# A change to a kernel

A Trainium2 kernel in Tile. Each change is traced through the code before it is run; then its result is given, and at the end why.

## The inputs

From the reference program:

~~~python
D_MODEL = 1024
BATCH = 1
SEQ = 256
DEPTH = 2
GLA_HEADS = 4
GLA_DK = 64
GLA_DV = 128
GLA_RANK = 16
GLA_TAU = 16.0
GLA_CHUNK = 64
DIFF_HEADS = 4
DIFF_DH = 64
DIFF_DV = 2 * DIFF_DH
Q_BLOCK = 128
A_QK = GLA_HEADS * GLA_DK
A_V = GLA_HEADS * GLA_DV
B_QK = DIFF_HEADS * 2 * DIFF_DH
B_V = DIFF_HEADS * DIFF_DV
EVEN_IN = 2 * A_QK + 2 * A_V + GLA_RANK + 2 * B_QK + B_V
EVEN_MIX = A_V + B_V
DIL_PATTERNS = ((128, 1), (512, 4), (2048, 16))
DIL_GROUPS = 3
DIL_HEADS = 4
DIL_DH = 128
ODD_IN = DIL_GROUPS * 3 * DIL_HEADS * DIL_DH
ODD_MIX = DIL_HEADS * DIL_DH
D_FF = 2816
CONV_W = 3
EPS = 1e-6
N_EVEN = (DEPTH + 1) // 2
N_ODD = DEPTH // 2
HEAD_DIM = 64
D_MIX = D_MODEL
DN_HEADS = 6
DN_WIDTH = DN_HEADS * HEAD_DIM
FX_HEADS = 6
FX_WIDTH = FX_HEADS * HEAD_DIM
POOL_GROUPS = 4
POOL_WIDTH = D_MIX - DN_WIDTH - FX_WIDTH
POOL_GROUP_DIM = POOL_WIDTH // POOL_GROUPS
POOL_WINDOWS = (2, 4, 8, 16)
CONV_WIDTH = 4
DN_CHUNK = 64
FX_BLOCK = 128
N_EXPERTS = 8
TOP_K = 2
def setup_inputs(seed=0):
    out = dict(first_inputs(seed))
    for name, value in second_inputs(seed + 1).items():
        if name != "x":
            out[name + "_2"] = value
    return out
def setup_inputs(seed=0):
    import zlib
    import numpy as np
    out = dict(_drawn_inputs(seed))
    spreads = {}
    factors = {'ev_gla_gain': 4.326,
     'ev_dq_gain': 3.449,
     'ev_dk_gain': 3.798,
     'ev_lq1': 3.946,
     'ev_lk1': 8.0,
     'ev_diff_gain': 3.469,
     'od_q_gain': 8.0,
     'od_k_gain': 8.0,
     'ffn_conv_b': 4.644,
     'dn_onorm_2': 4.983,
     'fx_qnorm_2': 7.998,
     'fx_knorm_2': 8.0,
     'ev_lk2': 3.254,
     'pool_scale_2': 4.501,
     'norm2_2': 3.708}
    for name, (base, spread) in spreads.items():
        noise = np.random.default_rng([zlib.crc32(name.encode()), seed]).standard_normal(out[name].shape)
        drawn = base * np.exp(spread * noise) if base else spread * noise
        out[name] = __import__('jax').numpy.asarray(drawn.astype(out[name].dtype))
    for name, factor in factors.items():
        out[name] = (out[name] * factor).astype(out[name].dtype)
    return out
~~~

## The kernel

This version passes the check below. Parts that the changes do not touch are left out, as marked.

~~~python
import numpy as np
import concourse.bass as bass
import concourse.tile as tile
from concourse import mybir
F32 = mybir.dt.float32
F32R = mybir.dt.float32r
BF16 = mybir.dt.bfloat16
I32 = mybir.dt.int32
AF = mybir.ActivationFunctionType
OP = mybir.AluOpType
AX = mybir.AxisListType.X
P = 128
S = 256
D = 1024
KT = D // P
DFF = 2816
FT = DFF // P
NE = 8
DE = 1536
EPS = 1e-6
NEG = -1e30
RAW_BUFS = 3
W_BUFS = 5
# ... lines 24 to 27 left out
MAN = {mybir.EngineType.PE}
TMP_BUFS = 3
MORE = {"mo": (0, 0), "f": (0, 4), "sw": (0, 4), "ev": (1, 1), "od": (1, 1)}
MP = 800
BK = 16
NB = P // BK
BLK = P * BK + BK
TH = P * P + P
# ... lines 36 to 42 stand in the diff
def rows_b(v):
    return np.repeat(v.reshape(1, -1), P, axis=0)
def units_cols(w, kper, c):
    k, n = w.shape
    kt = k // P
    a = w.reshape(kt // kper, kper, P, n // c, c).transpose(3, 0, 2, 1, 4)
    return np.ascontiguousarray(a).reshape(n // c * (kt // kper), P, kper * c)
# ... lines 50 to 54 left out
def tables(i):
    parts, out = [], {}
    def add(name, a, group):
        PRM[group, name] = (sum(p.shape[1] for p in parts), a.shape[1])
        parts.append(np.asarray(a, np.float32))
# ... lines 60 to 64 left out
    neg = lambda keep: np.where(keep, 0.0, NEG)
    two = lambda v: np.concatenate([v, v]).reshape(P, 1)
    tok = np.arange(S)
    add("ident", np.eye(P), "com")
# ... lines 69 to 96 left out
    qc, qb, kc, kb = (np.zeros((P, 6)) for _ in range(4))
# ... lines 98 to 111 left out
    for g, w in enumerate((2, 4, 8, 16)):
# ... lines 113 to 139 left out
    add("rtr", np.ascontiguousarray(i["router_2"][0].reshape(KT, P, NE).transpose(1, 0, 2)).reshape(P, -1), "mo")
    n = np.arange(NE)
    add("low8", rows_b(np.stack([n[None, :] < n[:, None]] * 2).astype(np.float32)), "mo")
    add("tri", np.concatenate([p < j, np.ones((P, P))], 1), "mo")
    add("slot", rows_b(np.arange(2 * CAP + P)), "mo")
    done("mo")
    return {"tab_" + k: v for k, v in out.items()}
HY = dict(dz=1152, da=1536, fq=1548, fk=1932, fv=2316, ff=2700, px=2706)
EV = dict(aq=0, ak=256, av=512, ag=1024, ar=1536, bq=1552, bk=2064, bv=2576)
def pack(i):
    gains = [i[n][l] for n, l in (("norm_mix", 0), ("norm_ffn", 0), ("norm_mix", 1), ("norm_ffn", 1), ("norm1_2", 0),
                                  ("norm2_2", 0), ("norm1_2", 1), ("norm2_2", 1))]
    a = {**tables(i), "gains": np.ascontiguousarray(np.stack([cols_t(g) for g in gains], 1)), "x": np.ascontiguousarray(i["x"].reshape(2, P, D))}
# ... lines 153 to 157 left out
    a["ev_o"] = units_cols(i["ev_w_out"][0], 2, D)
    for l in range(2):
        a[f"up{l}"] = units_cols(
            np.ascontiguousarray(i["ffn_w_up"][l].reshape(D, 2, FT, P).transpose(0, 2, 1, 3)).reshape(D, -1), 8, 256)
        a[f"dn{l}"] = units_cols(i["ffn_w_down"][l], 2, D)
    a["od_b"] = units_cols(i["od_w_in"][0], 4, 512)
    a["od_o"] = units_cols(i["od_w_out"][0], 2, D)
    for l in range(2):
        w = i["w_in_2"][l]
        small = np.zeros((D, P), np.float32)
# ... lines 168 to 173 left out
        a[f"hy_o{l}"] = units_cols(i["w_out_2"][l], 2, D)
    pair = lambda g, u, n: units_cols(
        np.ascontiguousarray(np.stack([g.reshape(D, n, P), u.reshape(D, n, P)], 2)).reshape(D, -1), 8, 256)
    a["fg_u"] = pair(i["ffn_gate_2"][0], i["ffn_up_2"][0], FT)
    a["fg_d"] = units_cols(i["ffn_down_2"][0], 2, D)
    g, u = (i[f"moe_{n}_2"][0] for n in ("gate", "up"))
    a["mo_h"] = np.concatenate([units_cols(np.ascontiguousarray(w[0, :, :512]), 4, 512) for w in (g, u)])
# ... lines 181 to 186 stand in the diff
    nc = tc.nc
    V, T, A, G = nc.vector, nc.tensor, nc.scalar, nc.gpsimd
    on = lambda s: stages is None or s in stages
    from contextlib import ExitStack
    from functools import partial
    with ExitStack() as es:
        pool = lambda name, **k: es.enter_context(tc.tile_pool(name=name, bufs=1, **k))
# ... lines 194 to 196 left out
        def ps(tag="sm", dt=F32):
            return pp.tile([P, 512], dt, tag=tag, name=tag, bufs=4)
# ... lines 199 to 204 left out
        def pr(name, lo=0, n=None):
            g = "com" if ("com", name) in PRM else tabs["now"]
            o, w = PRM[g, name]
            return tabs[g][:, o + lo : o + (w if n is None else lo + n)]
        x = cp.tile([P, 2, D], F32, name="x")
        nc.sync.dma_start(x[:, 0], a["x"][0])
        gains = cp.tile([P, 8, KT], F32, name="gains")
        nc.scalar.dma_start(gains, a["gains"])
        table_load(cp, "com")
        ident = pr("ident")
# ... lines 215 to 217 left out
        V.tensor_copy(identb, ident)
# ... lines 219 to 221 left out
        def after(inst, prev):
            if prev is not None:
                tc.add_manual_dep(
                    inst.ins, prev.name,
                    mybir.DependencyInfo(mybir.DependencyClass.NoSync, mybir.DependencyReason.DATA),
                    reason="order of the activation tables")
# ... lines 228 to 233 left out
        def wbuf(tag, n, dt, bufs):
            sp, extra, at = more_bufs.get(tag, (None, 0, 0))
            more_bufs[tag] = (sp, extra, (at + 1) % (bufs + extra))
            if at < bufs:
                return wp.tile([P, n], dt, tag=tag, name=tag, bufs=bufs)
            return sp.tile([P, n], dt, tag=tag, name=tag, bufs=extra)
        def more_weights(sp, raw, w):
            for tag, n in (("raw", raw), ("wh", w), ("wl", w)):
                more_bufs[tag] = (sp, n, 0)
        def wload(src, k, c):
            n = k * c
            raw = wbuf("raw", 2048, F32, RAW_BUFS)
            nc.sync.dma_start(raw[:, :n], src)
            w = []
            for i in range(0, n, n // 2):
                wh, wl = wbuf("wh", 1024, F32R, W_BUFS), wbuf("wl", 1024, F32R, W_BUFS)
                r, h, m = raw[:, i : i + n // 2], wh[:, : n // 2], wl[:, : n // 2]
                A.copy(h, r)
# ... lines 252 to 255 left out
        def mm3(o, lh, ll, rh, rl, first, last):
# ... lines 257 to 259 left out
        def split(oh, ol, src):
            A.copy(oh, src)
            V.tensor_sub(ol, src, oh.bitcast(F32))
# ... lines 263 to 284 left out
        def norm_turn(t, tag):
# ... lines 286 to 290 left out
            for n in range(2):
                p = ps(tag)
                for k in range(4):
                    kk = 4 * n + k
# ... lines 295 to 298 left out
        def proj_steps(src, u, hT, c=512):
            o = [ps("pj") for _ in range(2)]
            for hf in range(2):
                w = wload(src[u + hf], 4, c)
                for t in range(2):
                    s = slice(t * P, (t + 1) * P)
                    for k in range(4):
                        kk = hf * 4 + k
# ... lines 307 to 334 left out
        def head_pairs(src, tag):
# ... lines 336 to 338 left out
            for t in range(2):
                ts_ = slice(t * P, (t + 1) * P)
                for f in range(2):
                    q = o[f][:, t * S : (t + 1) * S]
                    for k in range(KT):
                        for i, (j, v) in enumerate(((0, 0), (0, 1), (1, 0))):
                            T.matmul(q, hT[j][:, k, ts_], w[f][k][v], start=t + k + i == 0, stop=k == KT - 1 and i == 2,
                                     skip_group_check=True)
# ... lines 347 to 351 left out
            p = ps("pj")
# ... lines 353 to 356 left out
        def ending(rows, acc, tag, more, head, late=False):
# ... lines 358 to 370 left out
        class Out:
            def __init__(self, src, units, m, more):
                self.src, self.units, self.m, self.more = src, units, m, more
                self.acc = None
                self.w = []
            def begin(self):
                if self.acc is None:
                    self.acc = [[ps("pj") for _ in range(2)] for _ in range(2)]
# ... lines 379 to 399 left out
        def group_rstd(sp, p, g, n, name, mean=True, i=0):
# ... lines 401 to 407 left out
        def grp(ap, g):
            return ap.rearrange("p (g n) -> p g n", g=g)
# ... lines 410 to 417 left out
        def rest(*gens):
            for g in gens:
                for _ in g:
                    pass
# ... lines 422 to 525 left out
                        po[t] = ps("pj")
# ... lines 527 to 550 left out
                at = sp.tile([P, 4, P], F32, name="at")
# ... lines 552 to 555 left out
                    p = ps("pj")
# ... lines 557 to 562 left out
                        p = ps("pj")
# ... lines 564 to 586 left out
                            p = ps("pj")
# ... lines 588 to 596 left out
                            p = ps("pj")
# ... lines 598 to 685 left out
                def up(f):
                    w = wload(a[f"up{l}"][f], 8, 256)
                    p = ps("pj")
                    for g in range(2):
                        proj_feat(p[:, g * S : (g + 1) * S], w, g, hT)
                    return p
# ... lines 692 to 801 left out
        def hybrid(l, more, head, next_head):
            hT = nrm["h"]
            with ExitStack() as s_:
# ... lines 805 to 815 left out
                    p = ps("pj")
# ... lines 817 to 876 left out
                    mult = sp.tile([P, 2], F32, name="mult")
# ... lines 878 to 971 left out
                    back = scratch.tile([12 * NB * BK * BK], F32, name="back", tag="back")
# ... lines 973 to 1004 left out
                def inverse(t, g):
                    if t:
                        lev = xp.tile([P, 1536], F32, tag=("xTh", "xTl")[g], name="lev", bufs=2)
                        at = {"U": 0, "Am": 384, "Tt": 768, "Q": 1152}
# ... lines 1009 to 1024 left out
                    for s in (16, 32):
                        Tt, Q = lt("Tt"), lt("Q")
                        pt, pq = ps(), ps()
                        for i in range(3):
                            T.matmul(pq[:, i * P : (i + 1) * P], Am[:, i], U[:, i], start=i == 0, stop=True,
                                     skip_group_check=True)
# ... lines 1031 to 1036 left out
                        for i in range(3):
                            T.matmul(pu[:, i * P : (i + 1) * P], Tt[:, i], Q[:, i], start=i == 0, stop=True,
                                     skip_group_check=True)
# ... lines 1040 to 1051 left out
                    for i in range(3):
                        T.matmul(pz[:, i * n : (i + 1) * n], AT[:, i], Y[:, i, :n], start=i == 0, stop=True,
                                 skip_group_check=True)
# ... lines 1055 to 1057 left out
                    for i in range(3):
                        T.matmul(pu[:, i * n : (i + 1) * n], U[:, i], Z[:, i, :n], start=i == 0, stop=True,
                                 skip_group_check=True)
# ... lines 1061 to 1067 left out
                def side_pool():
                    for f in range(2):
# ... lines 1070 to 1075 left out
                        for k in range(2 * f + 2):
                            nx = sp.tile([P, 16 + S], F32, tag="tmp", name="nx", bufs=TMP_BUFS)
                            sh = 1 << k
                            lo = slice(64, P) if k == 2 * f + 1 else slice(0, P)
# ... lines 1080 to 1084 left out
                        y = sp.tile([P, S], F32, tag="py", name="y", bufs=2)
# ... lines 1086 to 1092 left out
                    p = ps("pj")
# ... lines 1094 to 1112 left out
                            p = ps("pj")
# ... lines 1114 to 1126 left out
                        po = ps("pj")
                        for h0 in range(0, 6, 2):
                            s = ps("pj")
# ... lines 1130 to 1144 left out
                            pt = ps("pj")
# ... lines 1146 to 1161 left out
                k0 = chain(keys(0, 0), keys(0, 1), values(0), values(1))
                k1 = chain(keys(1, 0), keys(1, 1))
# ... lines 1164 to 1176 left out
                def state():
# ... lines 1178 to 1184 left out
                    for e in range(2):
                        A.copy(st[half(e), e:6:2], b6(pk[half(e), :384])[:, e::2])
                    V.tensor_copy(wT, grp(pw_[:, :384], 3))
                    yield
                    pv = ps()
                    for f in range(3):
                        T.matmul(pv[:, f * P : (f + 1) * P], wT[:, f], flat(st[:, 2 * f : 2 * f + 2]), start=f == 0,
                                 stop=True, skip_group_check=True)
                    V.tensor_sub(u1, uw1[:, 0], b6(pv[:, :384]))
                    yield
                def dn_out(t):
# ... lines 1196 to 1198 left out
                    for h in range(6):
                        q = po[:, h * 64 : (h + 1) * 64]
                        T.matmul(q, qkT[:, t, h], vn[:, h], start=h == 0, stop=t == 0, skip_group_check=True)
                        if t:
                            T.matmul(q, qd[:, h // 2], st[:, h], start=False, stop=True, skip_group_check=True)
# ... lines 1204 to 1211 left out
                    for f in range(3):
                        T.transpose(p[:, f * P : (f + 1) * P], od[:, f * P : (f + 1) * P], ident)
                    split(mh[:, 0:3, ts_], ml[:, 0:3, ts_], grp(p[:, :384], 3))
                    yield
                out_ = Out(a[f"hy_o{l}"], (2, 3, 1, 0), (mh, ml), more)
                body = out_.body()
                weave([chain(state(), dn_out(1)), dn_out(0)], [body])
                rest(body)
                rest(out_.first_tile())
                return out_.second_tile(next_head)
        def swiglu(more, head, next_head):
            hT = nrm["h"]
            with tc.tile_pool(name="swi", bufs=1) as sp:
                more_weights(sp, *MORE["sw"])
                acc = [[ps() for _ in range(2)] for _ in range(2)]
                def one(f):
                    w = wload(a["fg_u"][f], 8, 256)
                    p = ps("pj")
# ... lines 1230 to 1232 left out
                def mid(f, p):
                    u = sp.tile([P, S], F32, tag="u", name="u", bufs=3)
                    si = A.activation(u, p[:, :S], AF.Silu)
# ... lines 1236 to 1239 left out
                    split(ph[:, 0], pl[:, 0], u)
                    return ph, pl
                return up_down(one, mid, a["fg_d"], acc, more, sp, head, next_head)
        def moe(more, head, next_head):
            hT = nrm["h"]
            with tc.tile_pool(name="moe", bufs=1) as sp:
                table_load(sp, "mo")
                more_weights(sp, *MORE["mo"])
                xh = xp.tile([P, 2, D], F32R, tag="xTh", name="xh", bufs=2)
                xl = xp.tile([P, 2, D], F32R, tag="xTl", name="xl", bufs=2)
                for t in range(2):
                    split_gain([(xh[:, t], xl[:, t], x[:, t], nrm["r", t])])
                slots = pr("slot")
                pos = sp.tile([P, 2, NE], F32, name="pos")
                gates = sp.tile([P, 2, NE], F32, name="gates")
                sel = sp.tile([P, 2, NE], F32, name="sel")
# ... lines 1256 to 1261 stand in the diff
                rl = sp.tile([P, KT, NE], F32R, name="rl")
                split(rh, rl, grp(pr("rtr"), KT))
                def router():
                    p = ps()
                    for k in range(KT):
                        mm3(p[:NE, :S], rh[:, k], rl[:, k], hT[0][:, k], hT[1][:, k], k == 0, k == KT - 1)
                    lgT = sp.tile([NE, S], F32, name="lgT")
                    V.tensor_copy(lgT, p[:NE, :S])
                    yield
                    p = ps()
                    for t in range(2):
                        T.transpose(p[:, t * NE : (t + 1) * NE], lgT[:, t * P : (t + 1) * P], ident[:NE, :NE])
                    V.tensor_copy(lg, grp(p[:, : 2 * NE], 2))
                    sq = lambda name: sp.tile([P, 2, NE, NE], F32, tag="sq8", name=name, bufs=2)
                    d, r = sq("d"), sq("r")
                    V.tensor_tensor(d, lg.unsqueeze(2).to_broadcast([P, 2, NE, NE]),
                                    lg.unsqueeze(3).to_broadcast([P, 2, NE, NE]), op=OP.subtract)
                    low = pr("low8").rearrange("p (t i j) -> p t i j", t=2, i=NE)
                    V.scalar_tensor_tensor(r, d, 0.0, low, op0=OP.is_ge, op1=OP.mult)
                    V.scalar_tensor_tensor(r, d, 0.0, r, op0=OP.is_gt, op1=OP.max)
                    rank = sp.tile([P, 2, NE], F32, name="rank")
                    V.reduce_sum(rank, r, axis=AX)
                    V.tensor_scalar(selb, rank, 2.0, None, op0=OP.is_lt)
                    yield
                    p = ps()
                    T.matmul(p[:, :NE], trib[:, 0], selb[:, 0], start=True, stop=True, skip_group_check=True)
                    for t in range(2):
                        T.matmul(p[:, NE : 2 * NE], trib[:, 1 - t], selb[:, t], start=False, stop=t == 1,
                                 skip_group_check=True)
                    for t in range(2):
                        T.matmul(p[:, 2 * NE : 3 * NE], trib[:, 1], selb[:, t], start=False, stop=t == 1,
                                 skip_group_check=True)
                    V.tensor_scalar(sel, rank, 2.0, None, op0=OP.is_lt)
                    V.tensor_copy(pos, grp(p[:, : 2 * NE], 2))
# ... lines 1296 to 1301 stand in the diff
                    col = [sp.tile([P, 2], F32, name=f"col{i}") for i in range(2)]
                    V.reduce_max(col[0], lg, axis=AX)
                    V.tensor_sub(pb, lg, bc(col[0], NE))
                    A.activation(pb, pb, AF.Exp)
                    V.reduce_sum(col[1], pb, axis=AX)
                    V.reciprocal(col[1], col[1])
                    V.tensor_mul(pb, pb, bc(col[1], NE))
                    V.tensor_mul(pb, pb, sel)
                    V.reduce_sum(col[0], pb, axis=AX)
                    V.reciprocal(col[0], col[0])
                    V.tensor_mul(gates, pb, bc(col[0], NE))
                def first_up(mid):
                    o = {}
                    o[0, 0], o[0, 1] = yield from head
                    w = [wload(a["mo_h"][2 + half], 4, 512) for half in range(2)]
                    for t in range(2):
                        o[1, t] = ps("pj")
                        ts_ = slice(t * P, (t + 1) * P)
                        for half in range(2):
                            for k in range(4):
                                kk = half * 4 + k
                                mm3(o[1, t], hT[0][:, kk, ts_], hT[1][:, kk, ts_], *w[half][k], kk == 0, kk == KT - 1)
                            yield
                    uh = sp.tile([P, 2, 512], F32R, tag="yh", name="uh", bufs=1)
                    ul = sp.tile([P, 2, 512], F32R, tag="yl", name="ul", bufs=1)
                    for t in range(2):
                        u = sp.tile([P, 512], F32, tag="u", name="u", bufs=3)
                        last_silu[0] = A.activation(u, o[0, t], AF.Silu).ins
# ... lines 1330 to 1503 stand in the diff
                 partial(head_rows, a["hy_b1"], 0, 384), partial(head_rows, a["mo_h"], 0, 512), None]
        todo = [i for i in range(len(steps)) if on(i)]
        nrm["at"] = todo[0]
        norm_scale(0)
        norm_turn(0, "sm")
        head = heads[todo[0]]("pj")
        next(head)
# ... lines 1511 to 1519 left out
def kernel(**inputs):
    import concourse.bacc as bacc
    from concourse.bass_utils import run_bass_kernel_spmd
    arrays = pack({k: np.asarray(v) for k, v in inputs.items()})
    nc = bacc.Bacc("TRN2", target_bir_lowering=False, num_devices=1)
    aps = {n: nc.dram_tensor(f"in_{n}", v.shape, mybir.dt.from_np(v.dtype), kind="ExternalInput").ap()
           for n, v in arrays.items()}
    out = nc.dram_tensor("out_x", (2, P, D), F32, kind="ExternalOutput").ap()
    with tile.TileContext(nc, schedule_with_timeline_sim=True) as tc:
        build(tc, aps, out)
    r = run_bass_kernel_spmd(nc, [{f"in_{n}": v for n, v in arrays.items()}], core_ids=[0])
    return r.results[0]["out_x"].reshape(1, S, D)
~~~

## The check

Each version is built for the chip and then run in the instruction-level simulator with its race detector on. The run must end, and the outputs must be finite and agree with the reference within bounds. A version can fail by a data race, a semaphore race, a deadlock, NaN or inf, wrong values, a read of memory that it has not written, or a refusal by the build. The simulator fills memory that was never written with NaN and refuses most reads of bytes that still belong to an earlier tile. Tile gives a tile its slot at its first write; tiles of one tag take their slots in the order in which the code first writes them, while other ready work may be reordered; a deadlock over slots is found when the kernel is built. The race detector takes semaphore waits and drains, with what follows from them, as order. Queue order serves between TensorE's matmuls and transposes, except in the row-tile case below; on another engine it does not order a compute instruction's write after an earlier compute instruction's read, whatever the distance. It also counts as data races, when nothing orders them, two engines on one PSUM bank and 32-partition quadrant, reads included; two matmuls from different row tiles of one tiling mode into one bank and quadrant; and two Pool instructions in which different Q7 cores both read or both write the same 16 partitions, the cores being counted from each operand's start partition. A wait on an engine's compute instruction covers its earlier compute instructions. Most reads of SBUF or PSUM bytes last written under another tensor's name are refused, padding included.

## Change 1, to the kernel above

~~~diff
--- before.py
+++ after.py
@@ -36,7 +36,8 @@
 C32 = 32
 NT = 3
 CAP = C32 * NT
-MW_BUFS = 8
+UP_SLOTS = 9
+DN_SLOTS = 16
 Q = D // 4
 def cols_t(v):
     return np.ascontiguousarray(v.reshape(-1, P).T)
@@ -181,6 +182,43 @@
     a["mo_u"] = np.ascontiguousarray(np.stack([g, u], 1).reshape(NE, 2, KT, P, DE).transpose(0, 2, 1, 3, 4)).reshape(-1, P, DE)
     a["mo_d"] = np.ascontiguousarray(i["moe_down_2"][0]).reshape(-1, P, D)
     return a
+class Hand:
+    def __init__(self):
+        self.ops, self.count, self.wrote, self.read = [], {}, {}, {}
+    def op(self, eng, go, reads=(), writes=(), load=None):
+        waits = {}
+        def need(at, read=False):
+            if at[0] != eng or read and eng != "PE":
+                waits[at[0]] = max(waits.get(at[0], 0), at[1])
+        for r in reads:
+            if r in self.wrote:
+                need(self.wrote[r], True)
+        for w in writes:
+            for at in self.read.get(w) or ([self.wrote[w]] if w in self.wrote else []):
+                need(at)
+        lane, n = (load, 16) if load else (eng, 1)
+        self.count[lane] = self.count.get(lane, 0) + n
+        at = (lane, self.count[lane])
+        for r in reads:
+            self.read.setdefault(r, []).append(at)
+        for w in writes:
+            self.wrote[w], self.read[w] = at, []
+        self.ops.append((eng, waits, go, lane, n))
+    def emit(self, nc, engines, last):
+        sems = {lane: nc.alloc_semaphore("hand" + "".join(str(c) for c in lane if c not in " (),'")) if isinstance(lane, str)
+                else nc.alloc_semaphore("hand_" + "_".join(map(str, lane))) for lane in self.count}
+        for name, e in engines:
+            seen = {}
+            for eng, waits, go, lane, n in self.ops:
+                if eng == name:
+                    for w, v in waits.items():
+                        if v > seen.get(w, 0):
+                            e.wait_ge(sems[w], v)
+                            seen[w] = v
+                    go().then_inc(sems[lane], n)
+            if name == "SP":
+                for lane in last:
+                    e.wait_ge(sems[lane], self.count[lane])
 class Ctx:
     pass
 def build(tc, a, out, stages=None):
@@ -1256,6 +1294,7 @@
                 selb = sp.tile([P, 2, NE], BF16, name="selb")
                 lg = sp.tile([P, 2, NE], F32, name="lg")
                 mosti = sp.tile([P, 1], I32, name="mosti")
+                manyi = sp.tile([P, NE], I32, name="manyi")
                 trib = sp.tile([P, 2, P], BF16, name="trib")
                 V.tensor_copy(trib, grp(pr("tri"), 2))
                 rh = sp.tile([P, KT, NE], F32R, name="rh")
@@ -1296,6 +1335,7 @@
                     most = sp.tile([P, 1], F32, name="most")
                     V.reduce_max(most, p[:, 2 * NE : 3 * NE], axis=AX)
                     V.tensor_copy(mosti, most)
+                    V.tensor_copy(manyi, p[:, 2 * NE : 3 * NE])
                     yield
                 def shares():
                     pb = sp.tile([P, 2, NE], F32, name="pb")
@@ -1330,174 +1370,264 @@
                         V.tensor_mul(u, u, o[1, t])
                         split(uh[:, t], ul[:, t], u)
                     mid[0] = (uh, ul)
-                banks = {}
-                def bank(kind):
-                    b, at = banks[kind]
-                    banks[kind] = (b, (at + 1) % len(b))
-                    return b[at]
-                def experts(base, mid):
-                    oh = sp.tile([P, 2, NE, P], F32R, tag="oh", name="oh")
-                    def places(e):
-                        for t in range(2):
-                            V.tensor_scalar(oh[:, t, e], slots[:, base : base + P], pos[:, t, e : e + 1],
-                                            sel[:, t, e : e + 1], op0=OP.is_equal, op1=OP.mult)
-                    first = (0, 3, NE - 3)
-                    for e in range(3):
-                        places(e)
-                    made, turned, back = {}, {}, {}
-                    def gather(e):
+                first = (0, 3, NE - 3)
+                nk = DE // P
+                H = 2 * Q
+                oh = sp.tile([P, 2, NE, P], F32R, name="oh")
+                uTs = [sp.tile([P, nk, CAP], F32, name=f"uT{i}") for i in range(2)]
+                ohTs = [sp.tile([P, 2, P], F32R, name=f"ohT{i}") for i in range(2)]
+                y = sp.tile([P, D], F32, name="y")
+                class Experts:
+                    def __init__(self, base, mid, op):
+                        self.base, self.mid, self.op, self.many = base, mid, op, None
+                        self.at = {"up": 0, "dn": 0, "us": 0, "u": 0, "d": 0}
+                        self.made, self.where = {}, {}
+                        self.order, self.busy = [("u", 0, j) for j in range(UP_SLOTS)], set()
+                    def more(self):
+                        d, u = [("d", 0, j) for j in range(nk)], [("u", 0, j) for j in range(UP_SLOTS, 2 * KT)]
+                        self.order, d = self.order + d[:4], d[4:]
+                        while u or d:
+                            self.order += u[:1] + d[:1]
+                            u, d = u[1:], d[1:]
+                        for e in range(1, NE):
+                            self.order += [("u", e, j) for j in range(2 * KT)]
+                            if e > 1:
+                                self.order += [("d", e - 1, j) for j in range(nk)]
+                        self.order += [("d", NE - 1, j) for j in range(nk)]
+                        self.feed()
+                    def ring(self, name, n):
+                        i = self.at[name]
+                        self.at[name] = (i + 1) % n
+                        return i
+                    def bank(self, kind):
+                        return ("up", self.ring("up", 6)) if kind == "up" else ("dn", self.ring("dn", 2))
+                    def feed(self):
+                        while self.order:
+                            kind, e, j = self.order[0]
+                            slot = (kind, self.at[kind])
+                            if slot in self.busy:
+                                return
+                            self.order.pop(0)
+                            self.ring(kind, UP_SLOTS if kind == "u" else DN_SLOTS)
+                            self.busy.add(slot)
+                            self.where[kind, e, j] = slot
+                            if kind == "u":
+                                lo = 512 if e in self.mid else 0
+                                dst, src = ups[slot[1]][:, : 2 * (DE - lo) // 2], a["mo_u"][e * KT * 2 + j][:, lo:]
+                            else:
+                                dst, src = dns[slot[1]], a["mo_d"][e * nk + j]
+                            self.op("SP", lambda dst=dst, src=src: nc.sync.dma_start(dst, src), (), [slot], load=slot)
+                    def used(self, slots):
+                        self.busy -= set(slots)
+                        self.feed()
+                    def third(self, e, go):
+                        if self.many is None:
+                            return go()
+                        with T.If(self.many[e] > 2 * C32):
+                            go()
+                    def places(self):
+                        for e in range(NE):
+                            for t in range(2):
+                                V.tensor_scalar(oh[:, t, e], slots[:, self.base : self.base + P], pos[:, t, e : e + 1],
+                                                sel[:, t, e : e + 1], op0=OP.is_equal, op1=OP.mult)
+                    def gather(self, e):
                         for k0 in range(0, KT, 2):
                             for k in (k0, k0 + 1):
-                                p = bank("up")[:, : 3 * CAP]
-                                for n, (t, part) in enumerate((t, part) for t in range(2) for part in (xh, xl)):
-                                    T.matmul(p, part[:, t, k * P : (k + 1) * P], oh[:, t, e : e + 3, :CAP], start=n == 0, stop=n == 3)
+                                b = self.bank("up")
+                                p = banks[b][:, : 3 * CAP]
+                                def go(k=k, p=p):
+                                    for n, (t, part) in enumerate((t, part) for t in range(2) for part in (xh, xl)):
+                                        i = T.matmul(p, part[:, t, k * P : (k + 1) * P], oh[:, t, e : e + 3, :CAP], start=n == 0, stop=n == 3)
+                                    return i
+                                self.op("PE", go, (), [b])
                                 o, g = xg[k // 4][:, k % 4], nrm["g"][:, k : k + 1]
-                                A.activation(o, grp(p, 3), AF.Copy, scale=g) if k % 2 else V.tensor_scalar_mul(o, grp(p, 3), g)
+                                if k % 2:
+                                    self.op("ACT", lambda o=o, p=p, g=g: A.activation(o, grp(p, 3), AF.Copy, scale=g), [b], [("xg", k)])
+                                else:
+                                    self.op("DVE", lambda o=o, p=p, g=g: V.tensor_scalar_mul(o, grp(p, 3), g), [b], [("xg", k)])
                             yield
-                    def product(o, l, w, first, last):
-                        T.matmul(o, l, w, start=first, stop=last, skip_group_check=True)
-                    def up(e):
-                        lo = 512 if e in mid else 0
-                        n = (DE - lo) // 4
-                        o = [[bank("up") for _ in range(2)] for _ in range(NT)]
+                    def up(self, e):
+                        n = (DE - (512 if e in self.mid else 0)) // 4
+                        o = [[self.bank("up") for _ in range(2)] for _ in range(NT)]
                         for k in range(KT):
-                            for m in range(2):
-                                w = sp.tile([P, DE], F32, tag="mw", name="mw", bufs=MW_BUFS)
-                                nc.sync.dma_start(w[:, : 4 * n], a["mo_u"][(e * KT + k) * 2 + m][:, lo:])
-                                for t in range(NT):
+                            w = [self.where[("u", e, 2 * k + m)] for m in range(2)]
+                            def tiles(ts, k=k, w=w):
+                                for m in range(2):
+                                    for t in ts:
+                                        for g in range(4):
+                                            i = T.matmul(banks[o[t][m]][g * C32 : (g + 1) * C32, :n],
+                                                         xg[k // 4][:, k % 4, e - first[e // 3], t * C32 : (t + 1) * C32],
+                                                         ups[w[m][1]][:, g * n : (g + 1) * n], start=k == 0, stop=k == KT - 1,
+                                                         skip_group_check=True)
+                                return i
+                            def go(k=k, tiles=tiles):
+                                if k == 0:
+                                    return tiles(range(NT))
+                                self.third(e, lambda: tiles((2,)))
+                                return tiles((0, 1))
+                            self.op("PE", go, [*w, ("xg", k)], [b for bs in o for b in bs])
+                            self.used(w)
+                            yield
+                        self.made[e] = []
+                        for t in range(NT):
+                            i = self.ring("us", 3)
+                            u, gate, lin = us[i][:, :n], banks[o[t][0]][:, :n], banks[o[t][1]][:, :n]
+                            self.op("ACT", lambda u=u, p=gate: A.activation(u, p, AF.Silu), [o[t][0]], [("us", i)])
+                            self.op("DVE", lambda u=u, p=lin: V.tensor_mul(u, u, p), [o[t][1], ("us", i)], [("us", i)])
+                            self.made[e].append(i)
+                    def turn(self, e):
+                        uT = uTs[e % 2]
+                        k1 = 0
+                        if e in self.mid:
+                            k1 = 4
+                            u = self.mid[e]
+                            for k0 in (0, 2):
+                                b = self.bank("up")
+                                p = banks[b]
+                                def go(k0=k0, p=p, u=u):
+                                    for k in (k0, k0 + 1):
+                                        n = 0
+                                        for t in range(2):
+                                            for part in u:
+                                                i = T.matmul(p[:, (k - k0) * S : (k - k0 + 1) * S], part[:, t, k * P : (k + 1) * P],
+                                                             oh[:, t, :2], start=k == k0 and n == 0, stop=n == 3,
+                                                             skip_group_check=True)
+                                                n += 1
+                                    return i
+                                self.op("PE", go, ["yh", "yl"], [b])
+                                self.op("ACT", lambda k0=k0, p=p: A.copy(uT[:, k0 : k0 + 2], grp(p, 2)[:, :, :CAP]), [b], [("uT", e % 2)])
+                        c = (nk - k1) // 4
+                        for t, i in enumerate(self.made.pop(e)):
+                            b = self.bank("up")
+                            p, u = banks[b], us[i]
+                            def go(p=p, u=u):
+                                for i in range(c):
+                                    j = T.transpose(p[:, i * P : (i + 1) * P], u[:, i * P : (i + 1) * P], ident)
+                                return j
+                            self.op("PE", go, [("us", i)], [b])
+                            self.op("ACT", lambda p=p, t=t: A.copy(uT[:, k1:, t * C32 : (t + 1) * C32].rearrange("p (g c) n -> p c g n", c=c),
+                                                                  p[:, : c * P].rearrange("p (c g n) -> p c g n", c=c, g=4)), [b], [("uT", e % 2)])
+                        b = self.bank("up")
+                        p = banks[b]
+                        def go():
+                            for t in range(2):
+                                i = T.transpose(p[:CAP, t * P : (t + 1) * P], oh[:, t, e, :CAP].bitcast(F32), ident)
+                            return i
+                        self.op("PE", go, (), [b])
+                        self.op("ACT", lambda: A.copy(ohTs[e % 2][:CAP], p[:CAP, :S].rearrange("p (t n) -> p t n", t=2)), [b], [("ohT", e % 2)])
+                    def down(self, e):
+                        uT = uTs[e % 2]
+                        b0, b1 = self.bank("dn"), self.bank("dn")
+                        for k0 in range(0, nk, 2):
+                            w = [self.where[("d", e, k0 + i)] for i in range(2)]
+                            def halves(k0=k0, w=w):
+                                for i in range(2):
                                     for g in range(4):
-                                        product(o[t][m][g * C32 : (g + 1) * C32, :n], xg[k // 4][:, k % 4, e - first[e // 3], t * C32 : (t + 1) * C32],
-                                                w[:, g * n : (g + 1) * n], k == 0, k == KT - 1)
+                                        t, c = g % 2, g // 2 * H
+                                        j = T.matmul(banks[b0][g * C32 : (g + 1) * C32], uT[:, k0 + i, t * C32 : (t + 1) * C32],
+                                                     dns[w[i][1]][:, c : c + H], start=k0 + i == 0, stop=k0 + i == nk - 1, skip_group_check=True)
+                                return j
+                            def quarters(k0=k0, w=w):
+                                for i in range(2):
+                                    for g in range(4):
+                                        T.matmul(banks[b1][g * C32 : (g + 1) * C32, :Q], uT[:, k0 + i, 2 * C32 :],
+                                                 dns[w[i][1]][:, g * Q : (g + 1) * Q], start=k0 + i == 0, stop=k0 + i == nk - 1, skip_group_check=True)
+                            def go(k0=k0, halves=halves, quarters=quarters):
+                                self.third(e, quarters) if k0 else quarters()
+                                return halves()
+                            self.op("PE", go, [*w, ("uT", e % 2)], [b0, b1])
+                            self.used(w)
                             yield
-                        made[e] = []
-                        for t in range(NT):
-                            u = sp.tile([P, 384], F32, tag="u", name="u", bufs=3)
-                            A.activation(u[:, :n], o[t][0][:, :n], AF.Silu)
-                            V.tensor_mul(u[:, :n], u[:, :n], o[t][1][:, :n])
-                            made[e].append(u)
-                    def turn(e):
-                        uT = sp.tile([P, DE // P, CAP], F32, tag="uT", name="uT", bufs=2)
-                        turned[e] = uT
-                        k1 = 0
-                        if e in mid:
-                            k1 = 4
-                            u = mid[e]
-                            for k0 in (0, 2):
-                                p = bank("up")
-                                for k in (k0, k0 + 1):
-                                    n = 0
-                                    for t in range(2):
-                                        for part in u:
-                                            T.matmul(p[:, (k - k0) * S : (k - k0 + 1) * S], part[:, t, k * P : (k + 1) * P],
-                                                     oh[:, t, :2], start=k == k0 and n == 0, stop=n == 3,
-                                                     skip_group_check=True)
-                                            n += 1
-                                A.copy(uT[:, k0 : k0 + 2], grp(p, 2)[:, :, :CAP])
-                        c = (DE // P - k1) // 4
-                        for t, u in enumerate(made.pop(e)):
-                            p = bank("up")
-                            for i in range(c):
-                                T.transpose(p[:, i * P : (i + 1) * P], u[:, i * P : (i + 1) * P], ident)
-                            A.copy(uT[:, k1:, t * C32 : (t + 1) * C32].rearrange("p (g c) n -> p c g n", c=c),
-                                   p[:, : c * P].rearrange("p (c g n) -> p c g n", c=c, g=4))
-                        p = bank("up")
-                        for t in range(2):
-                            T.transpose(p[:CAP, t * P : (t + 1) * P], oh[:, t, e, :CAP].bitcast(F32), ident)
-                        ohT = sp.tile([P, 2, P], F32R, tag="ohT", name="ohT", bufs=2)
-                        A.copy(ohT[:CAP], p[:CAP, :S].rearrange("p (t n) -> p t n", t=2))
-                        back[e] = ohT
-                    def down(e):
-                        uT = turned.pop(e)
-                        acc = [bank("dn"), bank("dn")]
-                        nk = DE // P
-                        H = 2 * Q
-                        w = []
-                        for kk in range(nk):
-                            if kk % 4 == 0:
-                                raw = wbuf("raw", 2 * D, F32, RAW_BUFS)
-                                nc.sync.dma_start(grp(raw, 2), a["mo_d"][e * nk + kk : e * nk + kk + 2].rearrange("k p c -> p k c"))
-                                w += [raw[:, :D], raw[:, D:]]
-                            elif kk % 4 >= 2:
-                                one = wbuf(("wh", "wl")[kk % 2], D, F32, W_BUFS)
-                                nc.sync.dma_start(one, a["mo_d"][e * nk + kk])
-                                w.append(one)
-                            for g in range(4):
-                                t, c = g % 2, g // 2 * H
-                                product(acc[0][g * C32 : (g + 1) * C32], uT[:, kk, t * C32 : (t + 1) * C32],
-                                        w[kk][:, c : c + H], kk == 0, kk == nk - 1)
-                            for g in range(4):
-                                product(acc[1][g * C32 : (g + 1) * C32, :Q], uT[:, kk, 2 * C32 :], w[kk][:, g * Q : (g + 1) * Q],
-                                        kk == 0, kk == nk - 1)
-                            if kk % 2:
-                                yield
-                        yh = sp.tile([P, D], F32R, tag="yh", name="yh", bufs=1)
-                        yl = sp.tile([P, D], F32R, tag="yl", name="yl", bufs=1)
-                        y = sp.tile([P, D], F32, tag="y", name="y", bufs=1)
-                        A.copy(y[: 2 * C32, :H], acc[0][: 2 * C32])
-                        V.tensor_copy(y[: 2 * C32, H:], acc[0][2 * C32 :])
-                        for g in range(4):
-                            o, p = y[2 * C32 : CAP, g * Q : (g + 1) * Q], acc[1][g * C32 : (g + 1) * C32, :Q]
-                            V.tensor_copy(o, p) if g % 2 else A.copy(o, p)
-                        split(yh[:CAP], yl[:CAP], y[:CAP])
-                        back[e] = (back[e], yh, yl)
-                    def scatter(e, kind="dn"):
-                        ohT, yh, yl = back.pop(e)
+                        for eng, o, p, b in [("ACT", y[: 2 * C32, :H], banks[b0][: 2 * C32], b0), ("DVE", y[: 2 * C32, H:], banks[b0][2 * C32 :], b0)] + [
+                                (("ACT", "DVE")[g % 2], y[2 * C32 : CAP, g * Q : (g + 1) * Q], banks[b1][g * C32 : (g + 1) * C32, :Q], b1)
+                                for g in range(4)]:
+                            self.op(eng, lambda f=A.copy if eng == "ACT" else V.tensor_copy, o=o, p=p: f(o, p), [b], ["y" + eng])
+                        self.op("ACT", lambda: A.copy(yh[:CAP], y[:CAP]), ["yACT", "yDVE"], ["yh"])
+                        self.op("DVE", lambda: V.tensor_sub(yl[:CAP], y[:CAP], yh[:CAP].bitcast(F32)), ["yACT", "yDVE", "yh"], ["yl"])
+                    def scatter(self, e, kind="dn"):
                         for n in range(2):
                             for t in range(2):
                                 c = slice(n * 512, (n + 1) * 512)
-                                p = bank(kind)
-                                T.matmul(p, ohT[:CAP, t], yh[:CAP, c], start=True, stop=False)
-                                T.matmul(p, ohT[:CAP, t], yl[:CAP, c], start=False, stop=True)
-                                V.scalar_tensor_tensor(x[:, t, c], p, gates[:, t, e : e + 1], x[:, t, c],
-                                                       op0=OP.mult, op1=OP.add)
+                                b = self.bank(kind)
+                                p = banks[b]
+                                def go(c=c, t=t, p=p):
+                                    T.matmul(p, ohTs[e % 2][:CAP, t], yh[:CAP, c], start=True, stop=False)
+                                    return T.matmul(p, ohTs[e % 2][:CAP, t], yl[:CAP, c], start=False, stop=True)
+                                self.op("PE", go, [("ohT", e % 2), "yh", "yl"], [b])
+                                self.op("DVE", lambda c=c, t=t, p=p: V.scalar_tensor_tensor(x[:, t, c], p, gates[:, t, e : e + 1], x[:, t, c],
+                                                                                            op0=OP.mult, op1=OP.add), [b], [("x", t, n)])
                                 if e == NE - 1:
-                                    (nc.sync, nc.scalar)[t].dma_start(out[t][:, c], x[:, t, c])
+                                    self.op(("SP", "ACT")[t], lambda c=c, t=t: (nc.sync, nc.scalar)[t].dma_start(out[t][:, c], x[:, t, c]),
+                                            [("x", t, n)], [("out", t, n)], load=("out", t, n))
                                 yield
-                    rest(gather(0))
-                    for e in range(3, NE):
-                        places(e)
-                    for e in range(NE):
-                        side = scatter(e - 2) if e >= 2 else iter(())
-                        for k, _ in enumerate(up(e)):
-                            if k % 2 == 1:
-                                next(side, 0)
-                                next(side, 0)
-                        more_ = gather(first[(e + 1) // 3]) if e % 3 == 2 else iter(())
-                        if e:
-                            for k, _ in enumerate(down(e - 1)):
-                                next(more_, 0)
-                                if k == 3:
-                                    turn(e)
-                        else:
-                            turn(e)
-                    last = down(NE - 1)
-                    next(last)
-                    rest(scatter(NE - 2, "up"))
-                    rest(last)
-                    rest(scatter(NE - 1, "up"))
+                    def run(self):
+                        for e in range(NE):
+                            side = self.scatter(e - 2) if e >= 2 else iter(())
+                            for k, _ in enumerate(self.up(e)):
+                                if k % 2 == 1:
+                                    next(side, 0)
+                                    next(side, 0)
+                            more_ = self.gather(first[(e + 1) // 3]) if e % 3 == 2 else iter(())
+                            if e:
+                                for k, _ in enumerate(self.down(e - 1)):
+                                    next(more_, 0)
+                                    if k == 3:
+                                        self.turn(e)
+                            else:
+                                self.turn(e)
+                        last = self.down(NE - 1)
+                        next(last)
+                        rest(self.scatter(NE - 2, "up"))
+                        rest(last)
+                        rest(self.scatter(NE - 1, "up"))
+                def at_once(eng, go, reads=(), writes=(), load=None):
+                    go()
                 mid = {}
+                ups = [sp.tile([P, DE], F32, name=f"up{i}") for i in range(UP_SLOTS)]
                 with tc.manual_schedule(engines=MAN):
-                    first, route = first_up(mid), router()
-                    next(first)
+                    first_, route = first_up(mid), router()
+                    next(first_)
                     next(route)
-                    next(first)
+                    next(first_)
                     next(route)
-                    next(first)
+                    next(first_)
                     next(route)
                     shares()
-                    rest(first)
-                banks["up"] = ([ps("pj") for _ in range(4)] + [ps() for _ in range(2)], 0)
-                banks["dn"] = ([ps() for _ in range(2)], 0)
+                    rest(first_)
+                us = [sp.tile([P, 512], F32, tag="u", name="u", bufs=3) for _ in range(3)]
+                yh, yl = (t.rearrange("p t c -> p (t c)") for t in mid[0])
+                dns = [wbuf(tag, D, F32, W_BUFS) for _ in range(W_BUFS) for tag in ("wh", "wl")]
+                for _ in range(RAW_BUFS):
+                    raw = wbuf("raw", 2 * D, F32, RAW_BUFS)
+                    dns += [raw[:, :D], raw[:, D:]]
+                banks = {("up", i): ps("pj") if i < 4 else ps() for i in range(6)}
+                banks.update({("dn", i): ps() for i in range(2)})
                 xg = [xp.tile([P, KT // 2, 3, CAP], F32, tag=tag, name="xg", bufs=2) for tag in ("xTh", "xTl")]
+                main = Experts(0, mid, at_once)
                 with tc.manual_schedule(engines=MAN):
-                    experts(0, mid)
+                    main.places()
+                    main.feed()
+                    rest(main.gather(0))
+                main.many = [nc.values_load(manyi[:1, e : e + 1], engines=[mybir.EngineType.PE], min_val=0, max_val=S) for e in range(NE)]
+                hand = Hand()
+                main.op = hand.op
+                main.more()
+                main.run()
+                with tc.tile_critical():
+                    hand.emit(nc, (("SP", nc.sync), ("ACT", A), ("DVE", V), ("PE", T)), [("out", t, n) for t in range(2) for n in range(2)])
                 full = nc.values_load(mosti[:1, :1], min_val=0, max_val=S)
+                def over(base):
+                    with tc.manual_schedule(engines=MAN):
+                        e = Experts(base, {}, at_once)
+                        e.places()
+                        e.feed()
+                        rest(e.gather(0))
+                        e.more()
+                        e.run()
                 with tc.If(full > CAP):
-                    with tc.manual_schedule(engines=MAN):
-                        experts(CAP, {})
+                    over(CAP)
                     with tc.If(full > 2 * CAP):
-                        with tc.manual_schedule(engines=MAN):
-                            experts(2 * CAP, {})
+                        over(2 * CAP)
         steps = [even, partial(ffn, 0), odd, partial(ffn, 1), partial(hybrid, 0), swiglu, partial(hybrid, 1), moe]
         heads = [partial(head_rows, a["ev_b"], 8, 512), partial(head_pairs, a["up0"]), partial(head_rows, a["od_b"], 0, 512),
                  partial(head_pairs, a["up1"]), partial(head_rows, a["hy_b0"], 0, 384), partial(head_pairs, a["fg_u"]),
~~~

### Trace

1. The hunks, in order.
- Constants: `MW_BUFS = 8` gives way to `UP_SLOTS = 9` and `DN_SLOTS = 16`.
- `Hand`: records ops with named reads and writes, and emits one semaphore per engine or load lane.
- `manyi` [P, 8] I32 is added and written from `p[:, 2 * NE : 3 * NE]`.
- `experts` becomes the class `Experts`, on fixed tiles `oh`, `uTs`, `ohTs`, `y`, `ups`, `us`, `dns`, `banks`; `yh`, `yl` become views of `mid[0]`.
- `third` puts the matmuls of slot tile 2 under `T.If(self.many[e] > 2 * C32)`.
- The main pass after `gather(0)` is emitted by `hand.emit` inside `tc.tile_critical()`; the overflow passes use `at_once`.

2. The rules of `Hand.op`. A read waits on the last writer, on the same engine too unless it is PE. A write waits on `self.read.get(w)`, or on the last writer if no read came since. In that loop `need(at)` runs with `read=False`, so `at[0] != eng` fails for the same engine and no wait is recorded. A write waits on readers; a read never waits on another reader. Both gaps are tested below.

3. Slots. `dns` holds 5 × 2 + 3 × 2 = 16 views, equal to `DN_SLOTS`. The first `main.feed()` runs under `at_once` and loads `("u", 0, 0..8)` into `ups[0..8]`. `more()` orders d0 to d3, u9, d4, u10 and so on; `feed` issues d0 to d3 and stops at u9, since `("u", 0)` is busy. `up(0)` at k=0 frees slots 0 and 1, so u9, d4, u10, d5 go out. At k=4 it needs j=8 and 9, both placed. At k=7 it needs j=14 and 15, placed after k=2 and k=3. The 12 down units of expert 0 fit 16 slots. For expert 7, `("d", 6, j)` follows `("u", 7, j)` and is consumed after `up(7)`, so `self.where` has each key in time.

4. Load semaphores. Each slot has its own lane with `n = 16`. The Trainium skill, "DMA: Bandwidth & Descriptors", warns that two DMAs in flight on one semaphore can meet a wait early. A reload of a slot waits on the PE op in `self.read[slot]`, and that op waited on the previous load's full count. One DMA per lane is in flight. Lanes: 9 + 16 + 4 + 3 = 32 semaphores. The four `("out", t, n)` lanes reach 16 each, and SP waits for them through `last`.

5. Does the skipped tile disturb counts or values? In `up.go` and `down.go` the branch comes first and the returned instruction, from `tiles((0, 1))` or `halves()`, is unconditional, so `then_inc` fires on both paths. At k=0 and k0=0 all tiles run with `start` set, so the third tile's banks are always written and finite. With at most 64 tokens, `oh[..., 64:96]` is zero, so `ohTs` rows 64 to 95 are zero and `scatter` adds nothing from them. How the builder treats `T.If` under `tile_critical` is not printed.

6. Bank b0 in `down`. Evacuation: ACT reads `banks[b0][: 2 * C32]` (quadrants 0, 1) and DVE reads `banks[b0][2 * C32 :]` (quadrants 2, 3). For b1, g=0 and 2 go to ACT, g=1 and 3 to DVE, each on its own quadrant. The Trainium skill, "PSUM — Partial Sum Buffer", allows two engines on different quadrants of one bank. The next PE writer waits on all of `self.read[b]`. In `up`, ACT reads `o[t][0]` and DVE `o[t][1]`, different banks. No bank conflict arises here.

7. Bank reuse in the ring of 6. `up(0)` takes six banks, and `turn(0)` then reuses them in ring order: each PE op waits on that bank's reader (Silu or `tensor_mul`). The transposes read `("us", i)` and wait on the DVE `tensor_mul`. All waits point to earlier ops in the list, and each engine emits in list order, so the hand waits form no cycle.

8. `us[i]`. Silu on ACT writes it and waits on the PE transposes of the previous expert through `self.read`. `tensor_mul` reads and writes it in one instruction after waiting on ACT. `turn(e)` precedes `up(e + 1)` in `run`, so the ring of 3 closes.

9. `uT` has several ACT writers under one key. The first waits on the PE readers of `down(e - 2)`, the later ones follow it on ACT into disjoint columns, and PE waits on the last. `xg` in `gather(3)` waits on `up(2)` through `("xg", k)`.

10. `y`, under the keys `yACT` and `yDVE`. In `down(0)`: ACT copies write `yACT`; then `A.copy(yh[:CAP], y[:CAP])` (ACT, count a) and `V.tensor_sub(yl[:CAP], y[:CAP], ...)` (DVE, count b) each read both keys. So `read["yACT"] = read["yDVE"] = [(ACT, a), (DVE, b)]`. In `down(1)` the first ACT copy into `y[:64, :H]` drops (ACT, a) as same-engine and waits on DVE b. The op at b read `"yh"` and waited on ACT a, so that write is ordered after both reads.

11. The DVE side. In `down(1)`, `V.tensor_copy(y[: 2 * C32, H:], banks[b0][2 * C32 :])` waits on PE for b0 and on ACT a; (DVE, b) is dropped as same-engine. Is the write ordered after the read at b by a chain? The check does not take DVE queue order for a write after a read. The candidates:
- ACT a precedes b.
- The PE op is the last of `down(1)`. In list order b is issued at the end of iteration e=1; then come `up(2)` with `scatter(0)`, then `down(1)`. The PE op of `scatter(0)` reads `"yl"` and waits on DVE b. PE queue order carries that to `down(1)`'s last op, on which the DVE copy waits.
The chain closes through `["yh", "yl"]` in `scatter`. At the end, `rest(self.scatter(NE - 2, "up"))` stands before `rest(last)`, so `down(7)` is covered alike.

12. `yh`, `yl`. `down(0)` writes them over `mid[0]`; `turn(0)` declared `["yh", "yl"]` as reads, so both writes wait on PE. The DVE read of `yh` at b against ACT's next write is in `read["yh"]`. `x[:, t, c]` is read in place under a key listed only as a write: does `scatter(1)` wait on `scatter(0)`? `need(self.wrote[w])` is same-engine and dropped. The chain must run through PE: `scatter(0)`'s four ops use `dn` banks 0, 1, 0, 1, and `down(1)` writes both banks, waiting on DVE readers 3 and 4, which cover 1 and 2. `scatter(1)`'s DVE ops wait on later PE ops, so order holds through expert 6.

13. The last pair uses `"up"` banks. `scatter(6, "up")` takes four ring banks, which the rest of `down(7)` does not touch. But `down(7)` ends with `tensor_sub` into `yl`, later on DVE than those four ops; `scatter(7)`'s PE op waits on it, a wait that covers earlier DVE instructions, and each DVE op waits on that PE op. Closed. The stores wait on `("x", t, n)`.

14. New tiles. `ups[:, :1024]` is what `up(0)` reads, 4n = 1024. `manyi` is written before `values_load`. SBUF grows by one 6 KiB slot and 3 × 512 B; the total cannot be formed. `banks` takes four `pj` and four `sm` tiles, as before. `xg` takes the second slots of `xTh`, `xTl` beside `xh`, `xl`, unchanged.

15. Weighing. No printed line gives a fault. The riskiest access is DVE's rewrite of `y` after its own read in `tensor_sub`, closed by `scatter`'s PE read of `"yl"`. The remaining risk lies in space and in the builder's handling of the branch inside the critical section. The forecast is a pass.

Verdict before the run: it passes the check (chance of passing: 60 in 100).

### Result

The version passed the check. It also gave the right result on a Trainium2 chip.

## Why change 1 passed

A near version failed with a data race:

~~~text
RaceCondition: Single-core race (core 0)
READ(y_12145) without proper synchronization with prior op WRITE(y_12145) which is Activation instruction #1161, but this READ is only synchronized with Activation instructions through #1156.
Prior Instruction I-12820 : ACT TensorCopy wait:S[handPE]>=32 out=[dt.float32@y_12145_set:[[1024, 64], [1, 512]]] in=[dt.float32@sm_12350_set:[[512, 64], [1, 512]]]  update:S[handACT]++1
Current Instruction I-12824 : ACT TensorCopy wait:S[handDVE]>=9 out=[dt.float32r@uh_12315_set:[[1024, 96], [1, 1024]]] in=[dt.float32@y_12145_set:[[1024, 96], [1, 1024]]]  update:S[handACT]++1
~~~

From that version to this one:

~~~diff
--- before.py
+++ after.py
@@ -188,10 +188,10 @@
     def op(self, eng, go, reads=(), writes=(), load=None):
         waits = {}
-        def need(at):
-            if at[0] != eng:
+        def need(at, read=False):
+            if at[0] != eng or read and eng != "PE":
                 waits[at[0]] = max(waits.get(at[0], 0), at[1])
         for r in reads:
             if r in self.wrote:
-                need(self.wrote[r])
+                need(self.wrote[r], True)
         for w in writes:
             for at in self.read.get(w) or ([self.wrote[w]] if w in self.wrote else []):
~~~

The weak place is the end of `down`. ACT copies the banks into `y` under the key `"yACT"`, then `A.copy(yh[:CAP], y[:CAP])` reads them back on the same engine.

The line `if at[0] != eng or read and eng != "PE"`, reached by `need(self.wrote[r], True)`, makes that read wait on the last ACT writer of `y`. By the check's rule, that wait covers the two earlier ACT copies.

The near version dropped every same-engine wait, and its message names this pair in `down(0)`. I-12820 writes `[[1024, 64], [1, 512]]`, which is `y[: 2 * C32, :H]`. Its wait `handPE>=32` recounts as 8 + 6 + 8 + 4 + 4 + 2. I-12824 writes `uh`, of which `yh` is a view, and waits only on `handDVE>=9` (3 + 3 + 3). In this version it also waits for ACT count 19, counted from the code and shown by no run.

The rule comes from the message: ACT queue order was not accepted for a read after a write. The Trainium skill, "VectorE: DVE Perf Modes", agrees that such a read needs a semaphore, though its ScalarE measurement concerns an accumulator output. Before the change, Tile generated this wait. The near version on a chip: not run.

The trace in hindsight. The forecast was right. Step 2 decided it: "on the same engine too unless it is PE". Step 10 never applied that rule to ACT's read of `y`, and step 15 ranked DVE's rewrite of `y` first; its chain through `"yl"` holds.

Step 14 is false in "3 × 512 B": `first_up` already allocates tag `"u"` as `[P, 512]` with `bufs=3`, so that growth is 0. The 6144 B slot stands, and `manyi` adds 8 × 4 B of data.

Steps 5 and 14 rested on unprinted matter: `T.If` under `tile_critical`, the space total, and the other users of `xTh` and `xTl`. The build, the pass and the chip result settle these for these inputs.

To carry over. When Tile-scheduled code moves into `tile_critical` with hand-made semaphores, list every ACT, DVE or Pool instruction that reads bytes its own engine wrote, and confirm that a semaphore wait, direct or by a chain, or an explicit drain follows the last writer.
